# A change to a kernel

A Trainium2 kernel in raw Bass. Each change is traced through the code before it is run; then its result is given, and at the end why.

## The inputs

From the reference program:

~~~python
D_MODEL = 1024
BATCH = 1
SEQ = 256
DEPTH = 2
EPS = 1e-6
SSD_HEAD_DIM = 64
SSD_INNER = D_MODEL
SSD_HEADS = SSD_INNER // SSD_HEAD_DIM
SSD_GROUPS = 2
SSD_STATE = 128
SSD_CONV = 4
SSD_CHUNK = 128
SSD_XBC = SSD_INNER + 2 * SSD_GROUPS * SSD_STATE
MLA_HEADS = D_MODEL // 128
MLA_NOPE = 128
MLA_ROPE = 64
MLA_V = 128
MLA_Q_LORA = D_MODEL // 2
MLA_KV_LORA = D_MODEL // 4
MLA_QBLOCK = 128
ROPE_THETA = 10000.0
GDN_HEAD_K = 128
GDN_HEAD_V = 128
GDN_V_HEADS = D_MODEL // GDN_HEAD_V
GDN_QK_HEADS = GDN_V_HEADS // 2
GDN_CONV = 4
GDN_CHUNK = 64
GDN_QK = GDN_QK_HEADS * GDN_HEAD_K
GDN_VW = GDN_V_HEADS * GDN_HEAD_V
GDN_QKV = 2 * GDN_QK + GDN_VW
N_BRANCH = 3
D_FF = 4 * D_MODEL
IN_SIZES = (SSD_INNER, SSD_XBC, SSD_HEADS, MLA_Q_LORA, MLA_KV_LORA, MLA_ROPE,
            GDN_QKV, GDN_VW, GDN_V_HEADS, GDN_V_HEADS, N_BRANCH * D_MODEL)
GRID_W = 64
CTX_LEN = 256
N_MIXERS = 2
NA_HEADS = 16
NA_HEAD_DIM = D_MODEL // NA_HEADS
WIN_H = 8
WIN_W = 16
HG_HEADS = 8
def setup_inputs(seed=0):
    out = dict(first_inputs(seed))
    for name, value in second_inputs(seed + 1).items():
        if name != "x":
            out[name + "_2"] = value
    return out
def setup_inputs(seed=0):
    import zlib
    import numpy as np
    out = dict(_drawn_inputs(seed))
    spreads = {}
    factors = {'ssd_conv_b': 5.538,
     'ssd_d': 5.605,
     'ssd_norm_g': 3.997,
     'mla_q_norm_g': 8.0,
     'mla_kv_norm_g': 8.0,
     'gdn_norm_g': 7.365,
     'norm1_g_2': 6.145,
     'norm2_g_2': 3.082,
     'na_q_gain_2': 8.0,
     'na_k_gain_2': 8.0,
     'na_rpb_2': 7.372,
     'hg_lower_2': 6.313,
     'hg_norm_g_2': 8.0}
    for name, (base, spread) in spreads.items():
        noise = np.random.default_rng([zlib.crc32(name.encode()), seed]).standard_normal(out[name].shape)
        drawn = base * np.exp(spread * noise) if base else spread * noise
        out[name] = jnp.asarray(drawn.astype(out[name].dtype))
    for name, factor in factors.items():
        out[name] = (out[name] * factor).astype(out[name].dtype)
    return out
~~~

## The kernel

This version passes the check below. Parts that the changes do not touch are left out, as marked.

~~~python
import numpy as np
import concourse.bass as bass
from concourse import mybir
from contextlib import ExitStack
F32 = mybir.dt.float32
F32R = mybir.dt.float32r
AHEAD = 2
POOL_EVERY = 3
I32 = mybir.dt.int32
ALU = mybir.AluOpType
ACT = mybir.ActivationFunctionType
AX = mybir.AxisListType
EPS = 1e-6
T = 256
NEG = -1e30
RAW = 3
HI = 4
SLOT = 1024
# ... lines 19 to 23 left out
MATS = {
# ... lines 25 to 30 left out
def spans(name):
    k, _, _, parts = MATS[name]
    kt = k // 128
# ... lines 34 to 41 left out
    out, at = {}, 0
# ... lines 43 to 46 left out
class Queue:
    def __init__(self, sem):
        self.sem, self.items, self.n, self.held = sem, [], 0, []
    def __call__(self, fn, waits, signal=True):
        waits = [*self.held, *waits]
        self.held = []
        self.items.append((fn, waits, signal))
# ... lines 54 to 56 left out
    def here(self):
        return (self.sem, self.n)
# ... lines 59 to 68 left out
class Elementwise(Queue):
    def tt(self, out, a, b, op, *w):
        return self(lambda e: e.tensor_tensor(out, a, b, op), w)
    def ts(self, out, a, s1, s2, op0, op1, *w):
        if op1 is None:
            return self(lambda e: e.tensor_scalar(out, a, s1, None, op0), w)
        return self(lambda e: e.tensor_scalar(out, a, s1, s2, op0, op1), w)
    def stt(self, out, a, s, b, op0, op1, *w):
        return self(lambda e: e.scalar_tensor_tensor(out=out, in0=a, scalar=s, in1=b, op0=op0, op1=op1), w)
    def cp(self, out, a, *w):
        return self(lambda e: e.tensor_copy(out, a), w)
# ... lines 80 to 83 left out
    def fill(self, out, v, *w):
        return self(lambda e: e.memset(out, v), w)
    def scan(self, out, a, b, *w):
        return self(lambda e: e.tensor_tensor_scan(out, a, b, 0.0, ALU.mult, ALU.add), w)
    def pick(self, out, mask, data, *w):
        return self(lambda e: e.copy_predicated(out, mask, data), w)
class Scalar(Queue):
    def act(self, out, a, func, *w, bias=None, scale=1.0, acc=None):
        def fn(e):
            kw = {}
            if bias is not None:
                kw["bias"] = bias
            if acc is not None:
                kw["accum_out"] = acc
            return e.activation(out, a, func, scale=scale, **kw)
        return self(fn, w)
    def cp(self, out, a, *w):
        return self(lambda e: e.activation(out, a, ACT.Copy), w)
class Tensor(Queue):
    holds = 0
    def mm(self, parts, *w):
        self.holds = self.holds + sum(1 if p[1].dtype == F32R else 2 for p in parts)
        for i, (out, l, r, start, stop) in enumerate(parts):
            t = self(lambda e, o=out, l=l, r=r, s=start, p=stop: e.matmul(o, l, r, start=s, stop=p),
                     w if i == 0 else (), signal=i == len(parts) - 1)
        return t
    def tr(self, parts, ident, *w):
        self.holds += len(parts)
        for i, (out, a) in enumerate(parts):
            t = self(lambda e, o=out, a=a: e.transpose(o, a, ident), w if i == 0 else (),
                     signal=i == len(parts) - 1)
        return t
class Machine:
    def __init__(self, nc, ctx, d, plan):
        self.nc, self.ctx, self.d = nc, ctx, d
        self.plan_known = plan is not None
        self.pe, self.dv, self.ac, self.po = (
            c(self.sem(n)) for c, n in ((Tensor, "pe"), (Elementwise, "dv"), (Scalar, "ac"), (Elementwise, "po")))
        self.sp = Queue(self.sem("sp"))
        self.spseen = []
        self.ps = self.pb("ps", [128, 8, 512])
        self.bfree = [[] for _ in range(8)]
        self.bheld = [False] * 8
        self.bi = 0
        base = (nc.sbuf_base + 31) // 32 * 32
        self.slab = self.sb("slab", [128, ARENA])
        self.ring = self.sb("ring", [128, (2 * RAW + HI) * SLOT])
        self.home = base
        self.names = 0
        self.raw = [self.ring[:, i * SLOT:(i + 1) * SLOT] for i in range(2 * RAW)]
# ... lines 134 to 139 stand in the diff
        self.hfree = [[] for _ in range(HI)]
        self.units = 0
        self.highs = 0
        self.plan, self.starts, self.unit_of = [], [], []
        for chunk in plan or []:
            self.planned(chunk)
        self.asked = []
        self.ready = []
        self.flip = 0
        self.extra = []
    def sem(self, n):
        return self.ctx.enter_context(self.nc.semaphore("s_" + n))
    def sb(self, n, shape, dt=F32):
        return self.ctx.enter_context(self.nc.sbuf_tensor(n, shape, dt))
    def pb(self, n, shape):
        return self.ctx.enter_context(self.nc.psum_tensor(n, shape, F32))
    def rounded(self, at, n):
        self.names += 1
        t = self.nc.alloc_sbuf_tensor_at(f"r{self.names}", [128, n], F32R, offset=self.home + 4 * at)
        return t[:, 0:n]
    def mark(self, n):
        if self.plan_known:
            MARKS.append((n, self.pe.holds))
    def bank(self):
        b = self.bi
        self.bi = (b + 1) % 8
        assert not self.bheld[b]
        self.bheld[b] = True
        return b, self.bfree[b]
    def give(self, b, *tokens):
        self.bfree[b] = list(tokens)
        self.bheld[b] = False
    def barrier(self):
        now = [q.here() for q in (self.pe, self.dv, self.ac, self.po)]
        for q in (self.pe, self.dv, self.ac, self.po):
            q.held = list(now)
        self.extra = list(now)
    def dma(self, out, src, sem, waits=(), count=[0]):
        self.sp.items.append((lambda e: e.dma_start(out, src).then_inc(sem, 16), list(waits), False))
    def planned(self, chunk):
        if chunk[2] % 2 == 0:
            self.starts.append(len(self.plan))
        else:
            assert self.plan[-1] == (*chunk[:2], chunk[2] - 1)
        self.unit_of.append(len(self.starts) - 1)
        self.plan.append(chunk)
    def fetch(self):
        name, layer, c = self.plan[self.starts[self.units]]
        s = self.units % RAW
        src = self.d[name][layer, c // 2]
        at = 2 * s * SLOT
        self.dma(self.ring[:, at:at + src.shape[1]], src, self.rsem[s], self.rfree[s])
        self.units += 1
    def prepare(self):
        p = len(self.ready)
        name, layer, c = self.plan[p]
        while self.units <= self.unit_of[p]:
            self.fetch()
        cols = MATS[name][2]
        parts = spans(name)
        lo_, hi_ = parts[c % len(parts)]
        n = (hi_ - lo_) * cols
        u = self.unit_of[p]
        s, got = u % RAW, (self.rsem[u % RAW], 16 * (u // RAW + 1))
        i = 2 * s + c % 2
        raw = self.raw[i][:, 0:n]
        kn = lambda v: v.rearrange("p (k n) -> p k n", n=cols)
# ... lines 207 to 213 stand in the diff
        q = self.po if self.highs % POOL_EVERY == 0 else self.dv
        t = q.tt(lo, raw, hi.bitcast(F32), ALU.subtract, t, got)
        self.ready.append(((kn(hi), kn(lo)), t, s, h))
    def weight(self, name, layer, c):
        i = len(self.asked)
        self.asked.append((name, layer, c))
        if not self.plan_known:
            self.planned((name, layer, c))
        while c % 2 == 0 and self.units < min(self.unit_of[i] + RAW, len(self.starts)):
            self.fetch()
        while len(self.ready) < min(i + 1 + AHEAD, len(self.plan)):
            self.prepare()
        return self.ready[i]
    def done(self, w, token):
        self.rfree[w[2]] = [token]
        if w[3] is not None:
            self.hfree[w[3]] = [token]
    def splits(self, dst, src, ws):
        out = []
        for i in range(0, src.shape[1], 2):
            t = self.split([v[:, i:i + 2, 0:src.shape[2]] for v in dst], src[:, i:i + 2, :], *ws)
            out += [t, t]
        return out
    def norm(self, src, dst, n, inv, gain, shift, lhs, rs, sq, eps, ws):
        nt = src.shape[1]
        b, fr = self.bank()
        for i in range(0, nt, 2):
            t = self.ac.act(sq[:, i:i + 2, 0:n], src[:, i:i + 2, :], ACT.Square, *ws[i + 1])
            tm = self.pe.mm([(self.ps[:, b, 0:n], lhs, sq[:, i + k, 0:n], i + k == 0, i + k == nt - 1) for k in range(2)], t, *fr)
        o = rs[:, 0, 0:n]
        t = self.ac.act(o, self.ps[:, b, 0:n], ACT.Ln, tm, bias=eps, scale=inv)
        self.give(b, t)
        tr = self.ac.act(o, o, ACT.Exp, t, scale=-0.5)
# ... lines 247 to 265 left out
    def lin(self, *args):
        for _ in self.lins(*args):
            pass
    def lins(self, name, layer, chunks, x, n, evac, w):
        cols = MATS[name][2]
        rows = spans(name)
        per = 512 // n
        tiles = [(c, j) for c in chunks for j in range(cols // 128)]
        wt = None
        for g in range(0, len(tiles), per):
            group = tiles[g:g + per]
            b, fr = self.bank()
            for jj, (c, j) in enumerate(group):
                o = self.ps[:, b, jj * n:(jj + 1) * n]
                cs = slice(j * 128, (j + 1) * 128)
                for r, (k0, k1) in enumerate(rows):
                    if j == 0:
                        wt = self.weight(name, layer, c * len(rows) + r)
                    (wh, wl), tok, _, _ = wt
                    parts = [(o, a[:, k - k0, cs], v[:, k, 0:n], k == 0 and i == 0,
                              k == rows[-1][1] - 1 and i == 2) for k in range(k0, k1)
                             for i, (a, v) in enumerate(((wh, x[0]), (wh, x[1]), (wl, x[0])))]
                    if g + jj == 0:
                        for k in range(k0, k1):
                            t = self.pe.mm(parts[3 * (k - k0):3 * (k - k0) + 3], tok, *fr, w[k])
                    else:
                        t = self.pe.mm(parts, tok, *fr)
                    if j == cols // 128 - 1:
                        self.done(wt, t)
            out = self.ps[:, b, 0:len(group) * n].rearrange("p (a n) -> p a n", n=n)
            self.give(b, *evac(g, len(group), out, t))
            if (tiles[g][0] * len(rows) // 2) != (((tiles[g + per][0]) * len(rows)) // 2 if g + per < len(tiles) else -1):
                yield
    def fill(self, *jobs):
        for job in jobs:
            next(job, None)
    def finish(self, job):
        for _ in job:
            pass
    def lint(self, name, layer, chunks, x, blocks, evac, *w):
# ... lines 306 to 327 stand in the diff
    def stats(self, src, nt, per, n, inv, lhs, rs, sq, eps, *w):
        t = self.ac.act(sq[:, 0:nt, 0:n], src, ACT.Square, *w)
        groups = nt // per
        pb = 512 // n
        for g in range(0, groups, pb):
            m = min(pb, groups - g)
            b, fr = self.bank()
            tm = self.pe.mm([(self.ps[:, b, j * n:(j + 1) * n], lhs, sq[:, (g + j) * per + k, 0:n], k == 0,
                              k == per - 1) for j in range(m) for k in range(per)], t, *fr)
            o = rs[:, g:g + m, 0:n]
# ... lines 338 to 345 stand in the diff
    def __init__(self, m):
        self.m, self.t, self.at, self.top = m, m.slab, 0, 0
    def pair(self, kt, n):
        out = []
        for _ in range(2):
            ap = self(kt * n)
            out.append(self.m.rounded(self.at - kt * n, kt * n).rearrange("p (k n) -> p k n", k=kt))
        return out
    def __call__(self, *dims):
        n = int(np.prod(dims))
        ap = self.t[:, self.at:self.at + n]
        self.at += n
        assert self.at <= ARENA, self.at
# ... lines 359 to 363 left out
def modulation(M, S):
    t0 = M.ac.act(S["silc"], S["cvec"], ACT.Silu, *S["tx"])
    def piece(layer, g):
        b, fr = M.bank()
        for j in range(2):
            w, tok, s, h = M.weight("ada", layer, 2 * g + j)
            t = M.pe.mm([(M.ps[:, b, 2 * j:2 * j + 2], w[:, k, :], S["silc"][:, k, :], k == 0, k == 7) for k in range(8)],
                        tok, t0, *fr)
            M.done((w, tok, s, h), t)
        t = M.dv.tt(S["mods"][layer][:, 2 * g:2 * g + 2, :], M.ps[:, b, 0:4].rearrange("p (a b) -> p a b", b=2),
                    bc(S["vec2"][layer][0]["adab"][:, 2 * g:2 * g + 2].unsqueeze(2), [128, 2, 2]), ALU.add, t, *S["tx"])
        M.give(b, t)
    def pieces(layer):
        for g in range(24):
            piece(layer, g)
            yield
    S["ada"] = [pieces(0), pieces(1)]
def first_block(M, A, S):
    pe, dv, ac, po, ps = M.pe, M.dv, M.ac, M.po, M.ps
    C, x = S["c"], S["x"]
    ident = C["ident"]
    ones = C["ones"]
    one = ones[:, 0:1]
    eps = S["eps"]
    tx = S["tx"]
    base = A.at
    ang, kk, r, pos = A(T), A(T), A(T), A(T)
    v0, _ = S["vec1"]
# ... lines 392 to 406 left out
    A.at = base
    M.barrier()
    for layer in range(2):
        V, tv = S["vec1"] if layer == 0 else S["vec1b"]
        base = A.at
        xn = A.pair(8, T)
        mixed, gate, y, sq = (A(8, T) for _ in range(4))
        rs = A(8, T)
        keep = A.at
        ada = S["ada"][0]
# ... lines 417 to 419 left out
        def gates(chunk, dst, tokens):
            def eg(i, m, p, t):
                tokens[:] = [ac.act(dst[:, i:i + m, :], p, ACT.Sigmoid, t)]
                return tokens
# ... lines 424 to 429 left out
        def branch_out(yop, ty, wname, gate, tg, first, ms=None):
            M.mark("  out " + wname)
            ts = []
            def eo(i, m, p, t):
# ... lines 434 to 436 left out
                t2 = dv.tt(mixed[:, i:i + m, :], mixed[:, i:i + m, :], gate[:, i:i + m, :], ALU.add, t1)
                if ms is not None:
                    t2 = M.split([v[:, i:i + m, :] for v in ms], mixed[:, i:i + m, :], t2)
# ... lines 440 to 444 left out
        def conv(pad, dst, wname, tz, after):
            wv = V[wname]
            def ev(i0, m, p, t):
                tc = ac.cp(pad[:, i0:i0 + m, 3:3 + T], p, t)
                ts = [dv.ts(dst[:, i, :], pad[:, i, 0:T], wv[:, 4 * i:4 * i + 1], None, ALU.mult, None, tc, tz)
                      for i in range(i0, i0 + m)]
                for j in range(1, 4):
                    ts = [dv.stt(dst[:, i, :], pad[:, i, j:j + T], wv[:, 4 * i + j:4 * i + j + 1], dst[:, i, :],
# ... lines 453 to 457 left out
        sm, sp, sa, sb_, sc = A(2, 32), A(2, 24), A(2, 24), A(2, 24), A(2, 24)
# ... lines 459 to 470 left out
        tk = dv.ts(smask.rearrange("p (a b) -> p a b", a=2), sa, 0.01, None, ALU.is_lt, None, te)
# ... lines 472 to 476 left out
        b, fr = M.bank()
        P = ps[:, b, 0:48].rearrange("p (a b) -> p a b", a=2)
        Q = ps[:, b, 64:144].rearrange("p (a b) -> p a b", a=5)
        parts = []
# ... lines 481 to 487 left out
        t1 = ac.cp(cum, P, tm)
        t2 = ac.cp(tot[:, 0:4, 0:8], Q[:, 0:4, 0:8], tm)
# ... lines 490 to 498 left out
        tz = po.fill(pad[:, :, 0:3], 0.0)
# ... lines 500 to 502 left out
        job = M.lins("win", layer, range(0, 16), xn, T, conv(pad, acc, "gw", tz, silu), txn)
# ... lines 504 to 508 left out
        tk = dv.tt(acc[:, 4:8, :], acc[:, 4:8, :], rs[:, 4:8, :], ALU.mult, t)
        M.finish(job)
        A.at = top
# ... lines 512 to 514 left out
        M.barrier()
# ... lines 516 to 518 left out
        AT, X, XT = (A(16, 128) for _ in range(3))
        Y = mixed.rearrange("p a (b c) -> p (a b) c", c=128)
# ... lines 521 to 533 left out
        for c in range(2):
            cs = slice(c * 128, c * 128 + 128)
            for g in range(2):
# ... lines 537 to 541 left out
                D = Y[:, p0:p0 + 4, :]
# ... lines 543 to 597 left out
        M.barrier()
# ... lines 599 to 626 left out
        M.barrier()
        M.mark("gdn rhs")
        kd, kbg = AT, Y
        eg = sc[:, :, 0:8]
# ... lines 631 to 719 left out
        M.barrier()
        A.at = top
        branch_out(o, ty, "wgo", gate1, tg1, True)
        M.barrier()
        A.at = keep
# ... lines 725 to 729 left out
        tz = po.fill(pad[:, :, 0:3], 0.0)
# ... lines 731 to 736 left out
        M.barrier()
        A.at = top
        lat = M.slab[:, ARENA - 8 * T:ARENA].rearrange("p (a b) -> p a b", a=8)
# ... lines 740 to 744 left out
        gjob = gates(13, gate, tg2)
# ... lines 746 to 840 left out
        M.barrier()
        A.at = keep
# ... lines 843 to 845 left out
        M.barrier()
        A.at = keep
# ... lines 848 to 850 left out
        q12, kT, vt = A(12, T), A(8, T), A(2, 1024)
# ... lines 852 to 854 left out
        tk = M.norm(lat[:, 4:6, :], kn, T, 1 / 256, lambda i, c: V["kn"][:, i:i + 1], None, ones, rs[:, 1:2, :],
                    sq[:, 4:6, :], eps, [tl] * 2)
# ... lines 857 to 872 left out
        M.barrier()
        M.mark("mla attn")
        scale = 192 ** -0.5
# ... lines 876 to 878 left out
        def scores(i, hp):
# ... lines 880 to 902 left out
            for j in range(2):
                te = ac.act(Pv[:, j, 0:nk], Pv[:, j, 0:nk], ACT.Exp, t1, bias=mx[:, k0 + j:k0 + j + 1],
                            scale=scale, acc=den[:, k0 + j:k0 + j + 1])
# ... lines 906 to 918 left out
        def mixed_values(i, hp):
# ... lines 920 to 922 left out
            td = dv.recip(den[:, k0:k0 + 2], den[:, k0:k0 + 2], got["e", i, hp])
# ... lines 924 to 938 left out
        gjob = gates(15, gate, tg3)
        steps = [(i, hp) for i in range(2) for hp in range(4)]
# ... lines 941 to 950 left out
        M.barrier()
        A.at = keep
# ... lines 953 to 962 left out
        A.at = keep
        hid = A.pair(32, T)
        thid = []
        tmp = [A(2, T) for _ in range(3)]
        free = [[] for _ in range(3)]
        def up(i, m, p, t):
# ... lines 969 to 971 left out
            t2 = dv.tt(f, f, f, ALU.mult, t1, txn[-1])
# ... lines 973 to 977 left out
        tx = [dv.here()]
        A.at = base
        M.barrier()
    base = A.at
    sq, rs = A(8, T), A(8, T)
    t = M.stats(x, 8, 8, T, 1 / 1024, ones, rs, sq, eps, *tx)
    t = dv.tt(x, x, bc(rs[:, 0:1, :], [128, 8, T]), ALU.mult, t)
    t = dv.tt(x, x, bc(S["vec1"][0]["fn"].unsqueeze(2), [128, 8, T]), ALU.mult, t)
    A.at = base
    M.barrier()
    return t
def second_block(M, A, S, tx0):
    pe, dv, ac, po, ps = M.pe, M.dv, M.ac, M.po, M.ps
    C, x = S["c"], S["x2"]
    ident, ones, eps = C["ident"], C["ones"], S["eps"]
    LAT, CTX = slice(0, 256), slice(256, 512)
    cases = (LAT, CTX)
    tx = [tx0, *S["tx"]]
    for layer in range(2):
        V, tv = S["vec2"][layer]
        last = layer == 1
        base = A.at
        M.mark("ada")
        mod, A1, A2 = S["mods"][layer], A(8, 2), A(8, 2)
        h = A.pair(8, 512)
        early = A.at
        tmp = A(6144)
        sq = tmp[:, 0:4096].rearrange("p (a b) -> p a b", a=8)
        rs = tmp[:, 4096:6144].rearrange("p (a b) -> p a b", a=4)
        keep = A.at
        M.finish(S["ada"][layer])
        tmod = dv.here()
        for dst, g, off in ((A1, "n1", 8), (A2, "n2", 32)):
# ... lines 1011 to 1017 stand in the diff
                    for case in range(n // 256):
# ... lines 1019 to 1029 stand in the diff
            den, mx = A(8, 16), A(8, 16)
# ... lines 1031 to 1037 stand in the diff
            for src, gain, f in ((q, "qg", 0.125), (k, "kg", 1.0)):
                for g in range(2):
                    s4 = slice(4 * g, 4 * g + 4)
# ... lines 1041 to 1046 stand in the diff
            M.mark("na attn")
            bias = sq
            oF = h
            tpf, ttf = [[] for _ in range(4)], [[] for _ in range(4)]
            tbw = [[], []]
            bt = {}
            tof, got = [], {}
            def scores(i, hp):
                qs = slice(128 * i, 128 * i + 128)
                lat = i < 2
                ks = slice(0, 512) if lat else CTX
                k0 = 0 if lat else 256
                bs = (hp // 4) % 2
                bv = bias[:, 4 * bs:4 * bs + 4, :].rearrange("p a (b c) -> p (a b) c", c=256)
                if lat and hp % 4 == 0:
                    M.dma(bv, M.d["rpb"][i, bs], S["bsem"][bs], [*tbw[bs], first])
                    bt[bs] = (S["bsem"][bs], 16 * (i + 1))
                banks = []
                for j in range(2):
                    r = slice(64 * j, 64 * j + 64)
                    b, fr = M.bank()
                    banks.append((b, pe.mm([(ps[:, b, k0:512], q[r, hp, qs], k[r, hp, ks], True, True)], *fr, *w)))
                for j in range(2):
# ... lines 1070 to 1073 left out
                    if lat:
                        t1 = dv.tt(Pv[:, LAT], ps[:, b, LAT], bv[:, hd % 8, :], ALU.add, t, bt[bs], *tpf[s])
                        t2 = ac.cp(Pv[:, CTX], ps[:, b, CTX], t1, *tpf[s])
                        M.give(b, t1, t2)
# ... lines 1078 to 1100 left out
            def mixed_values(i, hp):
# ... lines 1102 to 1104 left out
                td = dv.recip(den[:, i, 2 * hp:2 * hp + 2], den[:, i, 2 * hp:2 * hp + 2], *te)
                b, fr = M.bank()
                parts = []
                for j in range(2):
                    hd = 2 * hp + j
                    parts += [(ps[:, b, 64 * j:64 * j + 64], PT4[:, hd % 4, kb * 128:kb * 128 + 128],
                               vt[:, kb, 64 * hd:64 * hd + 64], kb == blocks[0], kb == 3) for kb in blocks]
                t = pe.mm(parts, *[got["p", i, 2 * hp + j] for j in range(2)], *tvv, *fr)
                for j in range(2):
                    ttf[(2 * hp + j) % 4] = [t]
                t = dv.tt(ot[:, 128 * hp:128 * hp + 128].rearrange("p (a b) -> p a b", a=2),
                          ps[:, b, 0:128].rearrange("p (a b) -> p a b", a=2),
                          bc(den[:, i, 2 * hp:2 * hp + 2].unsqueeze(2), [128, 2, 64]), ALU.mult, t, td, *tof)
                M.give(b, t)
                if hp == 7:
                    for g in range(2):
                        b, fr = M.bank()
                        t1 = pe.tr([(ps[:, b, j * 128:j * 128 + 128], ot[:, 512 * g + j * 128:512 * g + j * 128 + 128])
                                    for j in range(4)], ident, t, *fr)
                        tof.append(t1)
                        M.give(b, M.split([v[:, 4 * g:4 * g + 4, 128 * i:128 * i + 128] for v in oF],
                                          ps[:, b, :].rearrange("p (a b) -> p a b", a=4), t1))
            first = pe.here()
            steps = [(i, hp) for i in range(4) for hp in range(8)]
            for n in range(len(steps) + 2):
                if n < len(steps):
                    scores(*steps[n])
                if 1 <= n <= len(steps):
# ... lines 1133 to 1138 stand in the diff
            M.lin("no", 0, range(8), oF, 512, onto_x(16, 512), [to] * 8)
            n = 512
        else:
            q, vt = A(8, 256), A(4, 1024)
            B, K = A(8, 512), A(8, 512)
# ... lines 1144 to 1151 stand in the diff
            t = dv.tt(lb.rearrange("p (a b) -> p a b", a=2), hl.rearrange("p (a b) -> p a b", a=2),
                      bc(mm_.unsqueeze(1), [128, 2, 16]), ALU.subtract, t)
            t = ac.act(lb, lb, ACT.Exp, t)
            t = dv.tt(mm_, lb[:, 0:16], lb[:, 16:32], ALU.add, t)
            t = dv.recip(mm_, mm_, t)
            t = dv.tt(lb.rearrange("p (a b) -> p a b", a=2), lb.rearrange("p (a b) -> p a b", a=2),
                      bc(mm_.unsqueeze(1), [128, 2, 16]), ALU.mult, t)
            t = dv.tt(mm_, lb[:, 0:16], lb[:, 16:32], ALU.add, t)
            t = dv.tt(mm_, mm_, lb[:, 0:16], ALU.subtract, t)
            tlb = dv.ts(p0_, mm_, -1.0, 1.0, ALU.mult, ALU.add, t)
# ... lines 1162 to 1170 stand in the diff
                E, Qt, Kt = (tmp[:, 2048 * i:2048 * i + 2048] for i in range(3))
                E3, Q3, K3 = (v.rearrange("p (a b) -> p a b", a=8) for v in (E, Qt, Kt))
                def ef(i, m, p, t, dr=dr):
                    t1 = ac.act(B[:, i:i + m, :], p, ACT.Sigmoid, t, tmask)
                    t2 = ac.act(K[:, i:i + m, :], p, ACT.Sigmoid, t, scale=-1.0)
# ... lines 1176 to 1197 stand in the diff
                kd = K3.rearrange("p a (b c) -> p a b c", b=2)
                for j in range(0, 8, 2):
                    b, fr = M.bank()
                    t = pe.tr([(ps[:, b, (2 * a + c) * 128:(2 * a + c) * 128 + 128],
                                K[:, j + a, 256 + 128 * c:384 + 128 * c]) for a in range(2) for c in range(2)], ident, tkd, *fr)
                    t = M.copy(Kt[:, 256 * j:256 * j + 512], ps[:, b, :], t)
                    M.give(b, t)
                    b, fr = M.bank()
                    t = pe.mm([(ps[:, b, 128 * a:128 * a + 128], kd[:, j + a, c, :],
                                vt[:, 2 + c, 128 * (j + a):128 * (j + a) + 128], c == 0, c == 1)
# ... lines 1208 to 1216 stand in the diff
                    t = pe.mm([(ps[:, b, (2 * a + c) * 128:(2 * a + c) * 128 + 128], K[:, j + a, 128 * c:128 * c + 128],
                                q[:, j + a, 128 * c:128 * c + 128], True, True) for a in range(2) for c in range(2)],
                              tk, tqg, *fr)
                    Pq = ps[:, b, :].rearrange("p (a c t) -> p a c t", a=2, c=2)
                    for c in range(2):
                        dst_ = AA[:, j:j + 2, c, 128 * c:128 * c + 128]
# ... lines 1223 to 1282 stand in the diff
                    else:
# ... lines 1284 to 1304 stand in the diff
        tmp2 = [A(per, n) for _ in range(3 * (2 // per))]
        free = [[] for _ in tmp2]
        ta_ = [None] * len(tmp2)
        thid = []
        def up(i, m, p, t):
            c, r = i // 4, i % 4
            s = (c * (2 // per) + (r % 2) // per) % len(tmp2)
            f = tmp2[s]
            if r < 2:
                ta_[s] = ac.act(f, p, ACT.Silu, t, *free[s])
                return [ta_[s]]
# ... lines 1316 to 1320 left out
        M.lin("fi", layer, range(44), h, n, up, th)
        M.lin("fo", layer, range(8), hid, n, onto_x(40, n), thid)
        tx = [dv.here()]
        A.at = base
        M.barrier()
    return tx[0]
def self_neg_max(dv, out, src, w):
    return dv(lambda e: e.tensor_reduce(out, src, AX.X, ALU.max, negate=True), w)
def program(nc, d, out, plan=None):
    with ExitStack() as ctx:
        M = Machine(nc, ctx, d, plan)
        x2 = M.sb("x2", [128, 8, 512])
        cst = M.sb("cst", [128, len(CONSTS), 128])
        o1, n1 = offsets(VEC1)
# ... lines 1335 to 1339 left out
        eps = M.sb("eps", [128, 1])
# ... lines 1341 to 1348 left out
        tx = [(sx, 16 * 7), te]
        C = {k: cst[:, i, :] for i, k in enumerate(CONSTS)}
        vec = lambda v, o, l: {k: v[:, l, a:b] for k, (a, b) in o.items()}
        S = {"c": C, "x": x2[:, :, 0:256], "x2": x2[:, :, :], "eps": eps[:, :], "tx": tx, "pos": posi[:, :],
             "cos": trig[:, 0:T], "sin": trig[:, T:2 * T], "trig": trig[:, :], "vec1": (vec(v1, o1, 0), tx), "vec1b": (vec(v1, o1, 1), tx),
             "vec2": [(vec(v2, o2, l), tx) for l in range(2)], "cvec": cvec[:, :, :], "silc": silc[:, :, :], "mods": [mods[:, l, :, :] for l in range(2)],
             "bsem": [M.sem("b0"), M.sem("b1")], "isem": M.sem("im"),
# ... lines 1356 to 1364 left out
        M.sp.items.append((lambda e: e.wait_ge(so, 16), [], False))
        block = ctx.enter_context(nc.Block())
        @block.sync
        def _(e):
            M.sp.play(e)
        @block.tensor
        def _(e):
            M.pe.play(e)
        @block.vector
        def _(e):
            M.dv.play(e)
        @block.scalar
        def _(e):
            M.ac.play(e)
        @block.gpsimd
        def _(e):
# ... lines 1381 to 1383 left out
ARENA = 34688
# ... lines 1385 to 1398 left out
    k, n, c, parts = MATS[name]
# ... lines 1400 to 1406 left out
def cols(v):
# ... lines 1408 to 1478 left out
~~~

## The check

Each version is built for the chip and then run in the instruction-level simulator with its race detector on. The run must end, and the outputs must be finite and agree with the reference within bounds. A version can fail by a data race, a semaphore race, a deadlock, NaN or inf, wrong values, a read of memory that it has not written, or a refusal by the build. The simulator fills memory that was never written with NaN and refuses most reads of bytes that still belong to an earlier tile.

## Change 1, to the kernel above

~~~diff
--- before.py
+++ after.py
@@ -134,6 +134,8 @@
         at = ARENA
         self.low = [self.rounded(at + i * SLOT, SLOT) for i in range(2 * RAW)]
         at += 2 * RAW * SLOT
+        self.lows2 = [self.rounded(ARENA + 2 * i * SLOT, 2 * SLOT) for i in range(RAW)]
+        self.highs2 = [self.rounded(at + 2 * i * SLOT, 2 * SLOT) for i in range(HI // 2)]
         self.high = [self.rounded(at + i * SLOT, SLOT) for i in range(HI)]
         self.rsem = [self.sem(f"raw{i}") for i in range(RAW)]
         self.rfree = [[] for _ in range(RAW)]
@@ -207,7 +209,7 @@
         if name == "ada":
             self.ready.append((kn(raw), got, s, None))
             return
-        h = self.highs % HI
+        h = 2 * (u % 2) + c % 2
         self.highs += 1
         hi, lo = self.high[h][:, 0:n], self.low[i][:, 0:n]
         t = self.ac.cp(hi, raw, got, *self.hfree[h])
@@ -306,22 +308,29 @@
         k_, _, cols, _ = MATS[name]
         kt = k_ // 128
         at = 0
-        for c in chunks:
-            wt = self.weight(name, layer, c)
-            (wh, wl), tok, _, _ = wt
+        both = 2 if cols == 128 else 1
+        for c in range(chunks[0], chunks[-1] + 1, both):
+            ws = [self.weight(name, layer, c + i) for i in range(both)]
+            toks = [v[1] for v in ws]
+            (wh, wl), _, unit, h = ws[0]
+            if both == 2:
+                pair = lambda v: v.rearrange("p (c k n) -> p k c n", c=2, k=kt)
+                wh, wl = pair(self.highs2[h // 2]), pair(self.lows2[unit])
             for m in range(blocks):
-                for c0 in range(0, cols, 512):
-                    n = min(512, cols - c0)
+                for c0 in range(0, both * cols, 512):
+                    n = min(512, both * cols - c0)
                     b, fr = self.bank()
                     parts = []
+                    o = self.ps[:, b, 0:n]
                     for k in range(kt):
                         for i, (a, v) in enumerate(((x[0], wh), (x[0], wl), (x[1], wh))):
-                            parts.append((self.ps[:, b, 0:n], a[:, k, m * 128:m * 128 + 128], v[:, k, c0:c0 + n],
-                                          k == 0 and i == 0, k == kt - 1 and i == 2))
-                    t = self.pe.mm(parts, tok, *fr, *w)
-                    self.give(b, *evac(m, at + c0, self.ps[:, b, 0:n], t))
-            self.done(wt, t)
-            at += cols
+                            v = v[:, k, :, :] if both == 2 else v[:, k, c0:c0 + n]
+                            parts.append((o, a[:, k, m * 128:m * 128 + 128], v, k == 0 and i == 0, k == kt - 1 and i == 2))
+                    t = self.pe.mm(parts, *toks, *fr, *w)
+                    self.give(b, *evac(m, at + c0, o, t))
+            for v in ws:
+                self.done(v, t)
+            at += both * cols
     def copy(self, out, src, *w):
         self.flip ^= 1
         return self.ac.cp(out, src, *w) if self.flip else self.dv.cp(out, src, *w)
@@ -338,8 +347,8 @@
             t1 = self.ac.act(o, self.ps[:, b, 0:m * n].rearrange("p (a n) -> p a n", a=m), ACT.Ln, tm,
                              bias=eps, scale=inv)
             self.give(b, t1)
-            last = self.ac.act(o, o, ACT.Exp, t1, scale=-0.5)
-        return last
+        o = rs[:, 0:groups, 0:n]
+        return self.ac.act(o, o, ACT.Exp, t1, scale=-0.5)
 def bc(ap, shape):
     return ap.to_broadcast(shape)
 class Arena:
@@ -1011,7 +1020,8 @@
             tmod = dv.stt(dst, mod[:, off:off + 8, :], 1.0, bc(V[g].unsqueeze(2), [128, 8, 2]), ALU.add, ALU.mult, tmod)
         def modulated(Am, off, n, w):
             return M.norm(x[:, :, 0:n], h, n, 1 / 1024, lambda i, c: Am[:, i, c:c + 1], lambda i, c: mod[:, off + i, c:c + 1],
-                          ones, rs, sq, eps, [w] * 8)
+                          ones, rs, sq, eps, w)
+        tnew = []
         def onto_x(goff, n):
             def ev(i, m, p, t):
                 for j in range(m):
@@ -1019,11 +1029,11 @@
                         s = cases[case]
                         t1 = dv.stt(x[:, i + j, s], p[:, j, s], mod[:, goff + i + j, case:case + 1], x[:, i + j, s],
                                     ALU.mult, ALU.add, t)
+                    tnew.append([t1])
                 return [t1]
             return ev
         M.mark("mod1")
-        th = modulated(A1, 0, 512, [*tx, tmod])
-        M.barrier()
+        th = modulated(A1, 0, 512, [[*tx, tmod]] * 8)
         if layer == 0:
             q, k, vt = A(8, 512), A(8, 512), A(4, 1024)
             P4, PT4, ot = A(4, 512), A(4, 512), A(1024)
@@ -1031,7 +1041,7 @@
             M.lin("nqkv", 0, range(8), h, 512, lambda i, m, p, t: [M.copy(q[:, i:i + m, :], p, t)], th)
             M.lin("nqkv", 0, range(8, 16), h, 512, lambda i, m, p, t: [M.copy(k[:, i:i + m, :], p, t)], th)
             tqk = [ac.here(), dv.here()]
-            M.lint("nqkv", 0, range(16, 24), h, 4, lambda m, c0, p, t: [M.copy(vt[:, m, c0:c0 + 128], p, t)], th[-1])
+            M.lint("nqkv", 0, range(16, 24), h, 4, lambda m, c0, p, t: [M.copy(vt[:, m, c0:c0 + 256], p, t)], th[-1])
             tvv = [ac.here(), dv.here()]
             M.mark("na norm")
             w = tqk
@@ -1041,6 +1051,7 @@
                     t = M.stats(src[:, s4, :], 4, 1, 512, 1 / 64, C["bd64"], rs, sq, eps, *w)
                     t = dv.tt(src[:, s4, :], src[:, s4, :], rs, ALU.mult, t)
                     w = [t]
+                    M.fill(*[S["ada"][1]] * 3)
                 t = dv.ts(src, src, V[gain], f, ALU.mult, ALU.mult, t)
                 w = [t]
             M.barrier()
@@ -1133,6 +1144,8 @@
                     turned(*steps[n - 1])
                 if n >= 2:
                     mixed_values(*steps[n - 2])
+                if n % 2:
+                    M.fill(S["ada"][1])
             to = dv.here()
             M.barrier()
             M.mark("na out")
@@ -1144,8 +1157,16 @@
             St, AA = A(8, 128), A(8, 2, 256)
             masks = S["trig"][:, 0:480]
             lb, p0_, mm_ = A(32), A(16), A(16)
+            g_ = M.slab[:, early - 8192:early - 4096].rearrange("p (a b) -> p a b", a=8)[:, :, CTX]
+            tgg = []
+            def eg(i, m, p, t):
+                tgg[:] = [ac.act(g_[:, i:i + m, :], p, ACT.Silu, t)]
+                return tgg
+            gjob = M.lins("hin", 0, range(16, 24), h, 256, eg, th)
+            sets = [[tmp[:, 1024 * (3 * i + j):1024 * (3 * i + j + 1)].rearrange("p (a b) -> p a b", a=4) for j in range(3)]
+                    for i in range(2)]
             Mu = masks[:, :].bitcast(mybir.dt.uint8).rearrange("p (a b) -> p a b", b=128)
-            M.dma(tmp[:, 0:1920], M.d["imask"], S["isem"], M.extra)
+            M.dma(tmp[:, 0:1920], M.d["imask"], S["isem"], [th[-1]])
             tmask = dv.cp(masks.bitcast(mybir.dt.uint8), tmp[:, 0:1920], (S["isem"], 16))
             hl = V["hl"]
             t = dv.tt(mm_, hl[:, 0:16], hl[:, 16:32], ALU.max, *tv)
@@ -1162,9 +1183,10 @@
             LB, OM = mm_, p0_
             M.lin("hin", 0, range(8), h, 256, lambda i, m, p, t: [ac.act(q[:, i:i + m, :], p, ACT.Silu, t)], th)
             tqg = ac.here()
-            M.lint("hin", 0, range(8, 16), h, 4, lambda m, c0, p, t: [M.copy(vt[:, m, c0:c0 + 128], p, t)], th[-1])
+            M.lint("hin", 0, range(8, 16), h, 4, lambda m, c0, p, t: [M.copy(vt[:, m, c0:c0 + 256], p, t)], th[-1])
             tvv = [ac.here(), dv.here()]
             ta0 = po.fill(AA, 0.0)
+            tz = po.fill(tmp[:, 1920:6144], 0.0, th[-1])
             o1 = ones[:, 0:1]
             for dr in range(2):
                 M.mark("hg proj")
@@ -1176,22 +1198,30 @@
                     for j in range(i, i + m):
                         d = 8 * dr + j
                         dv.ts(B[:, j, :], B[:, j, :], OM[:, d:d + 1], LB[:, d:d + 1], ALU.mult, ALU.add, t1, tlb)
-                        dv.ts(K[:, j, :], K[:, j, :], OM[:, d:d + 1], None, ALU.mult, None, t2, tlb)
+                        tef.append(dv.ts(K[:, j, :], K[:, j, :], OM[:, d:d + 1], None, ALU.mult, None, t2, tlb))
                     return [t2]
-                M.lin("hin", 0, range(24 + 8 * dr, 32 + 8 * dr), h, 512, ef, th)
-                t = dv.ts(B, B, 1e-19, None, ALU.max, None, dv.here())
-                tk = t
-                t = ac.act(B, B, ACT.Ln, t)
+                tef = []
+                job = M.lins("hin", 0, range(24 + 8 * dr, 32 + 8 * dr), h, 512, ef, th)
                 rev = slice(None, None, -1)
-                for j in range(8):
-                    lat, ctx = B[:, j, LAT], B[:, j, CTX]
-                    if dr:
-                        lat = lat[:, ::-1]
-                    else:
-                        ctx = ctx[:, ::-1]
-                    on = bc(o1, [128, 256])
-                    dv.scan(lat, on, lat, t)
-                    tsn = dv.scan(ctx, on, ctx, t)
+                def sums(j0):
+                    s4 = slice(j0, j0 + 4)
+                    t = dv.ts(B[:, s4, :], B[:, s4, :], 1e-19, None, ALU.max, None, tef[-1])
+                    t = ac.act(B[:, s4, :], B[:, s4, :], ACT.Ln, t)
+                    for j in range(j0, j0 + 4):
+                        lat, ctx = B[:, j, LAT], B[:, j, CTX]
+                        if dr:
+                            lat = lat[:, ::-1]
+                        else:
+                            ctx = ctx[:, ::-1]
+                        on = bc(o1, [128, 256])
+                        dv.scan(lat, on, lat, t)
+                        tsn = dv.scan(ctx, on, ctx, t)
+                    return tsn
+                M.fill(*[job] * 3)
+                sums(0)
+                M.finish(job)
+                tk = tef[-1]
+                tsn = sums(4)
                 src, dst = (slice(257, 512), slice(256, 511)) if dr == 0 else (slice(256, 511), slice(257, 512))
                 t = ac.act(E3[:, :, 0:255], B[:, :, src], ACT.Exp, tsn)
                 tkd = dv.tt(K[:, :, dst], K[:, :, dst], E3[:, :, 0:255], ALU.mult, t, tk)
@@ -1208,9 +1238,8 @@
                                for a in range(2) for c in range(2)], t, *tvv, *fr)
                     tst = ac.cp(St[:, j:j + 2, :], ps[:, b, 0:256].rearrange("p (a b) -> p a b", a=2), t)
                     M.give(b, tst)
-                tuse = [t]
                 Bl, Kl = B[:, :, LAT], K[:, :, LAT]
-                tA = [ta0]
+                use = [[t, tsn, tkd], [t, tsn, tkd]]
                 M.mark("hg levels")
                 for j in range(0, 8, 2):
                     b, fr = M.bank()
@@ -1223,60 +1252,91 @@
                         if dr == 0:
                             t1 = dv.pick(dst_, bc(Mu[:, 14:15, :], [128, 2, 128]), Pq[:, :, c, :], t, tmask, ta0)
                         else:
-                            t2 = dv.tt(E3[:, j:j + 2, 128 * c:128 * c + 128], Pq[:, :, c, :], bc(ident.unsqueeze(1), [128, 2, 128]), ALU.mult, t, *tuse)
-                            t1 = dv.tt(dst_, dst_, E3[:, j:j + 2, 128 * c:128 * c + 128], ALU.add, t2)
+                            own = sets[j // 4][0][:, j % 4:j % 4 + 2, 128 * c:128 * c + 128]
+                            t2 = dv.tt(own, Pq[:, :, c, :], bc(ident.unsqueeze(1), [128, 2, 128]), ALU.mult, t, *use[j // 4])
+                            t1 = dv.tt(dst_, dst_, own, ALU.add, t2)
                     M.give(b, t1)
-                tdd = t1
-                for lv in range(8):
+                    use[j // 4].append(t1)
+                td, tq2, tk2, prod = [None, None], [None, None], [None, None], {}
+                def sides(v, hf):
+                    v = v.rearrange("p a (n r) -> p a n r", r=2 * hf)
+                    left, right = v[:, :, :, 0:hf], v[:, :, :, hf:2 * hf]
+                    return (right, left) if dr == 0 else (left, right)
+                def decays(lv, i):
                     hf = 1 << lv
                     mid = hf - 1 if dr == 0 else hf
-                    nb_ = 256 // (2 * hf)
-                    b4 = Bl.rearrange("p a (n r) -> p a n r", r=2 * hf)
-                    e4 = E3.rearrange("p a (n r) -> p a n r", r=2 * hf)
-                    mb = bc(b4[:, :, :, mid:mid + 1], [128, 8, nb_, hf])
-                    left, right = slice(0, hf), slice(hf, 2 * hf)
-                    qside, kside = (right, left) if dr == 0 else (left, right)
-                    dv.tt(e4[:, :, :, qside], b4[:, :, :, qside], mb, ALU.subtract, tsn, tdd, *tuse)
-                    t = dv.tt(e4[:, :, :, kside], mb, b4[:, :, :, kside], ALU.subtract)
-                    t = ac.act(E, E, ACT.Exp, t)
-                    tq_ = po.tt(Q3, q, E3, ALU.mult, t, tqg, *tuse)
-                    tk_ = dv.tt(K3, Kl, E3, ALU.mult, t, tk, *tuse)
-                    tdd = tq_
-                    tuse = []
+                    Bh, E3 = Bl[:, 4 * i:4 * i + 4, :], sets[i][0]
+                    mb = bc(Bh.rearrange("p a (n r) -> p a n r", r=2 * hf)[:, :, :, mid:mid + 1], [128, 4, 256 // (2 * hf), hf])
+                    (eq, ek), (bq, bk) = sides(E3, hf), sides(Bh, hf)
+                    dv.tt(eq, bq, mb, ALU.subtract, tsn, *use[i])
+                    t = dv.tt(ek, mb, bk, ALU.subtract)
+                    td[i] = ac.act(E3, E3, ACT.Exp, t)
+                def scaled(lv, i):
+                    hf = 1 << lv
+                    E3, Q3, K3 = sets[i]
+                    (eq, ek), (qq, _), (_, kk) = sides(E3, hf), sides(Q3, hf), sides(K3, hf)
+                    tq2[i] = po.tt(qq, sides(q[:, 4 * i:4 * i + 4, :], hf)[0], eq, ALU.mult, td[i], tqg, tz, *use[i])
+                    tk2[i] = (po if lv % 2 else dv).tt(kk, sides(Kl[:, 4 * i:4 * i + 4, :], hf)[1], ek, ALU.mult, td[i], tk, tz, *use[i])
+                def between(lv, i):
+                    _, Q3, K3 = sets[i]
+                    prod[lv, i] = []
                     if lv < 7:
-                        mk = bc(Mu[:, 7 * dr + lv:7 * dr + lv + 1, :], [128, 2, 128])
-                        for j in range(0, 8, 2):
+                        for j in range(0, 4, 2):
                             b, fr = M.bank()
                             t = pe.mm([(ps[:, b, (2 * a + c) * 128:(2 * a + c) * 128 + 128], K3[:, j + a, 128 * c:128 * c + 128],
                                         Q3[:, j + a, 128 * c:128 * c + 128], True, True) for a in range(2) for c in range(2)],
-                                      tq_, tk_, *fr)
+                                      tq2[i], tk2[i], *fr)
+                            prod[lv, i].append((b, t))
+                    else:
+                        sb_, tb_ = (0, 1) if dr == 0 else (1, 0)
+                        b, fr = M.bank()
+                        t = pe.mm([(ps[:, b, a * 128:a * 128 + 128], K3[:, a, 128 * sb_:128 * sb_ + 128],
+                                    Q3[:, a, 128 * tb_:128 * tb_ + 128], True, True) for a in range(4)], tq2[i], tk2[i], *fr)
+                        prod[lv, i].append((b, t))
+                    use[i] = [t, tq2[i], tk2[i]]
+                def placed(lv, i):
+                    last_ = None
+                    for n_, (b, t) in enumerate(prod[lv, i]):
+                        j = 4 * i + 2 * n_
+                        if lv < 7:
+                            mk = bc(Mu[:, 7 * dr + lv:7 * dr + lv + 1, :], [128, 2, 128])
                             Pq = ps[:, b, :].rearrange("p (a c t) -> p a c t", a=2, c=2)
                             for c in range(2):
-                                t1 = dv.pick(AA[:, j:j + 2, c, 128 * c:128 * c + 128], mk, Pq[:, :, c, :], t, tmask, ta0)
-                            M.give(b, t1)
-                    else:
-                        sb_, tb_ = (0, 1) if dr == 0 else (1, 0)
-                        for j in range(0, 8, 4):
-                            b, fr = M.bank()
-                            t = pe.mm([(ps[:, b, a * 128:a * 128 + 128], K3[:, j + a, 128 * sb_:128 * sb_ + 128],
-                                        Q3[:, j + a, 128 * tb_:128 * tb_ + 128], True, True) for a in range(4)], tq_, tk_, *fr)
-                            t1 = dv.cp(AA[:, j:j + 4, sb_, 128 * tb_:128 * tb_ + 128],
-                                       ps[:, b, :].rearrange("p (a t) -> p a t", a=4), t, ta0)
-                            M.give(b, t1)
-                    tuse = [t, tdd]
-                t = ac.act(E3, Bl, ACT.Exp, tsn, *tuse, tk_)
-                tq_ = dv.tt(Q3, q, E3, ALU.mult, t)
+                                last_ = dv.pick(AA[:, j:j + 2, c, 128 * c:128 * c + 128], mk, Pq[:, :, c, :], t, tmask, ta0)
+                        else:
+                            sb_, tb_ = (0, 1) if dr == 0 else (1, 0)
+                            last_ = dv.cp(AA[:, j:j + 4, sb_, 128 * tb_:128 * tb_ + 128],
+                                          ps[:, b, :].rearrange("p (a t) -> p a t", a=4), t, ta0)
+                        M.give(b, last_)
+                    return last_
+                steps = [(lv, i) for lv in range(8) for i in range(2)]
+                decays(*steps[0])
+                for n_ in range(17):
+                    if n_ < 15:
+                        decays(*steps[n_ + 1])
+                    if n_ < 16:
+                        scaled(*steps[n_])
+                        between(*steps[n_])
+                    if n_ > 0:
+                        t1 = placed(*steps[n_ - 1])
+                    if dr and n_ % 2:
+                        M.fill(gjob)
+                tq_ = []
+                for i in range(2):
+                    E3, Q3, _ = sets[i]
+                    t = ac.act(E3, Bl[:, 4 * i:4 * i + 4, :], ACT.Exp, tsn, *use[i])
+                    tq_.append(dv.tt(Q3, q[:, 4 * i:4 * i + 4, :], E3, ALU.mult, t))
                 O = x[:, :, CTX]
                 for j in range(0, 8, 2):
                     b, fr = M.bank()
                     parts = []
                     for a in range(2):
                         oo = ps[:, b, 256 * a:256 * a + 256]
-                        parts.append((oo, St[:, j + a, :], Q3[:, j + a, :], True, dr == 0))
+                        parts.append((oo, St[:, j + a, :], sets[j // 4][1][:, (j + a) % 4, :], True, dr == 0))
                         if dr:
                             parts += [(oo, vt[:, c, 128 * (j + a):128 * (j + a) + 128], AA[:, j + a, c, :], False, c == 1)
                                       for c in range(2)]
-                    t = pe.mm(parts, tq_, tst, *([t1] if dr else []), *fr)
+                    t = pe.mm(parts, *tq_, tst, *([t1] if dr else []), *fr)
                     P = ps[:, b, :].rearrange("p (a b) -> p a b", a=2)
                     if dr == 0:
                         to = dv.cp(O[:, j:j + 2, :], P, t)
@@ -1284,21 +1344,15 @@
                         to = dv.tt(O[:, j:j + 2, :], O[:, j:j + 2, :], P, ALU.add, t)
                     M.give(b, to)
                 M.barrier()
-            g_ = B.rearrange("p a b -> p (a b)")[:, 0:2048].rearrange("p (a b) -> p a b", a=8)
-            M.lin("hin", 0, range(16, 24), h, 256, lambda i, m, p, t: [ac.act(g_[:, i:i + m, :], p, ACT.Silu, t)], th)
-            tqg = ac.here()
             t = M.stats(O, 8, 1, 256, 1 / 128, ones, S["rs8"](A, AA), sq, eps, to)
             t = dv.tt(O, O, S["rs8"](A, AA), ALU.mult, t)
-            to = dv.stt(O, O, V["hn"], g_, ALU.mult, ALU.mult, t, tqg)
-            M.barrier()
+            to = dv.stt(O, O, V["hn"], g_, ALU.mult, ALU.mult, t, *tgg)
             os_ = [v[:, :, 0:256] for v in h]
             M.lin("ho", 0, range(8), os_, 256, onto_x(16, 256), M.splits(os_, O, [to]))
             n = 256
-        M.barrier()
         A.at = keep
         M.mark("ffn2")
-        th = modulated(A2, 24, n, [dv.here()])
-        M.barrier()
+        th = modulated(A2, 24, n, tnew)
         A.at = early
         hid = A.pair(22, n)
         per = 512 // n
~~~

### Trace

1. Hunks in order:
   - `lows2`/`highs2` alias the low and high slots.
   - `h` becomes `2 * (u % 2) + c % 2`.
   - `lint` takes two 128-column chunks per bank.
   - `stats` runs one final Exp.
   - `modulated` takes a list of lists, and `tnew` is new.
   - Barriers go after both `modulated` calls and before the second one.
   - vt evacuations widen to 256.
   - `ada[1]` pieces are filled in layer 0.
   - `g_`, `gjob`, `sets` and `tz` appear, and the imask DMA waits on `th[-1]`.
   - `tef`/`sums` split the scans.
   - The levels are pipelined over two half sets, with one-sided Q3/K3 writes.
   - The tail loses its late gate projection and barriers.

2. Aliases. `low[i]` stands at ARENA + i*1024, `lows2[s]` at ARENA + 2s*1024, so it covers low 2s and 2s+1. `highs2[h//2]` covers high 2(h//2) and the next. For unit u, h is 2(u%2) or that plus 1, and `ws[0]` has c even, so `highs2[u % 2]` is right. With kt=8, cols=128 a chunk fills all 1024 words, and "(c k n)" matches. The chunks start at 16 and 8, both even. Both producer tokens are in `toks`. Output is 256 fp32, half a bank. MATS is left out, so first-block `lint` calls with 128 columns cannot be checked.

3. Can a high slot be reused before `done`? `weight(i)` prepares through i+2. For i the first chunk of unit u, i+2 is the first of u+1, whose slot was last used by i-2, already done. In the paired `lint`, `weight(i+1)` prepares i+3 in the other parity, last held by i-1. With one ada unit between u and u+2, the chunk with the same slot is prepared only at ada's `weight(i+2)`, after `done(i)`. Jobs yield at unit boundaries. Consecutive single-chunk units would break this, but none is printed.

4. Raw slots. `fetch` reaches unit u+2, whose slot belonged to u-1, released by its last `done`. The imask DMA blocks later fetches on SP, but `th[-1]` needs only the norm and weight preparations queued earlier, whose fetches precede it. No cycle appears.

5. `stats`. Each group's Ln is on ScalarE, and the last `t1` counts behind all earlier ones. `rs[:, 0:groups, 0:n]` is 4x512 in "na norm" and 8x256 for O. All of it was written by Ln. In the final `stats` of the first block groups=1. Closed.

6. `tnew`. Layer 0, n=512: m=1, eight calls, eight entries. Layer 1, n=256: m=2, four calls, two entries each, eight. `norm` indexes `ws[i + 1]` for i=0,2,4,6, up to 7. A pair shares its call's tokens or waits on the later, and VectorE's count covers the earlier. The list is new in each layer.

7. Barriers removed around `modulated`. Could the norm overwrite h while "no" or "ho" reads it? h is rewritten after the statistics matmul, which waits on squares of tiles 6 and 7, whose updates waited on the last output matmul. Could `hid` overwrite sq and rs too soon? The first "fi" group waits on every `w[k]`, so the first `up` follows all eight `th` tokens. The norm's hidden lines feed those tokens. In layer 0 `stats` writes sq after `tqk`, which follows the "nqkv" matmuls that wait on `th`.

8. Ada fills. Four calls of three pieces give 12, then odd n in 0..33 gives 17 more, and 24 suffice. Each piece gives its bank back. Layer 1 takes `dv.here()` after `finish`, which covers the writes to mods[1].

9. imask DMA. It writes tmp 0:1920, sq tiles 0 to 3, waiting on `th[-1]` only. Is every earlier reader of those bytes covered? The statistics matmuls are, through rs. The normalisation and split readers are in lines 247 to 265, left out. If all ends on VectorE and ScalarE in order, the last token covers them. If halves alternate to GpSimd, it might not. Not decidable from the printed lines. The same holds for `tz`.

10. `tz` fills 1920:6144, and ScalarE later writes E3[:, :, 0:255], touching 1920:2047, waiting on `tsn`. Is `tz` before it? At least six "hin" chunks are prepared after `tz`, and every third subtract is on `po`. Its count lies beyond `tz`, and the matmul waits on it, then the sigmoids, `tef`, `tsn`. `tmask` precedes on VectorE. Closed.

11. `g_` is the CTX columns of h's high half: early-8192 is the start of the pair, stride 512. Last reads of CTX are the dr=1 projections, finished on PE before `gjob` is filled. `gjob` reads columns 0:256 only. Odd `n_` gives eight fills for four groups. `splits` later writes LAT only. `tgg` holds the last Silu token.

12. `sums`. Three fills emit chunks 0 to 5, and tiles 0 to 3 are ready for `sums(0)`. `tef[-1]` is a VectorE count beyond the B updates. `sums(4)` follows `finish`. `tk = tef[-1]` covers K.

13. Levels. The sets occupy 0:3072 and 3072:6144. Initial `use` holds PE's last state matmul, `tsn` and `tkd`. n_=0: `decays(0,1)` on set 1, `scaled(0,0)`. n_=1: `decays(1,0)` waits on `use[0]` from `between(0,0)`, namely the matmul and both products, so E3, Q3 and K3 are free. n_=15: no decay, level 7 on set 1. n_=16: only `placed`. Banks: at most four held, and `gjob` takes the next, free one.

14. Unwritten sides. A level writes only Q's side and K's side, but the matmul reads whole 128 blocks. Bytes were all written: 0:1920 by the DMA, the rest by `tz`, later by E, Kt and earlier levels. A stale token column affects only its own row or column of the product, and the mask picks the written pairs. Level 7 with dr=0 reads K3 block 0 and Q3 block 1, both fully written. Values stay bounded since exponents are at most zero.

15. Final part. Exp waits on `use[i]`, so PE has finished with Q3 and both multiplies with E3. `*tq_` carries both halves, and `sets[j // 4][1][:, (j + a) % 4, :]` picks the right heads. GpSimd touches only SBUF. The per-`dr` barrier stays.

16. Weighing: the riskiest new access is the imask DMA into sq behind `th[-1]`, whose cover depends on unprinted norm lines. The one-sided Q3/K3 reads close with `tz` and the masks. No printed line shows a fault, so the forecast is that the version should pass, with a data race as the likeliest alternative.

Verdict before the run: it passes the check (chance of passing: 75 in 100).

### Result

The version read memory that it had not written, or went out of bounds.

~~~text
RuntimeError: Attempt to read data for sbuf tensor r10_58 (id: 17) accessed memory that's potentially conflicting with
  - r12_60 (line 160, 
~~~

## Trying a fix

The message says that a read of r10_58 touched bytes conflicting with r12_60; line 160, printed for r12_60 before the cut, is the allocation in `rounded`. `low` takes names 1 to 6, `lows2` 7 to 9, `highs2` 10 and 11, `high` 12 to 15. So r10 is `highs2[0]` and r12 is `high[0]`, on the same bytes. `prepare` writes `hi` through `high[h]`, then the paired `lint` reads `wh` through `highs2[h // 2]`, the first operand of each accumulation. The bytes still belong to r12. The two added allocation lines, with the paired read through them, set it off. Each byte must be written and read through one tensor. `lows2` against `low` has the same slip. Slicing single slots from the wide tensors serves every user and keeps the pairing.

~~~diff
--- before.py
+++ after.py
@@ -133,9 +133,9 @@
         self.raw = [self.ring[:, i * SLOT:(i + 1) * SLOT] for i in range(2 * RAW)]
         at = ARENA
-        self.low = [self.rounded(at + i * SLOT, SLOT) for i in range(2 * RAW)]
+        self.lows2 = [self.rounded(at + 2 * i * SLOT, 2 * SLOT) for i in range(RAW)]
+        self.low = [self.lows2[i // 2][:, i % 2 * SLOT:(i % 2 + 1) * SLOT] for i in range(2 * RAW)]
         at += 2 * RAW * SLOT
-        self.lows2 = [self.rounded(ARENA + 2 * i * SLOT, 2 * SLOT) for i in range(RAW)]
         self.highs2 = [self.rounded(at + 2 * i * SLOT, 2 * SLOT) for i in range(HI // 2)]
-        self.high = [self.rounded(at + i * SLOT, SLOT) for i in range(HI)]
+        self.high = [self.highs2[i // 2][:, i % 2 * SLOT:(i % 2 + 1) * SLOT] for i in range(HI)]
         self.rsem = [self.sem(f"raw{i}") for i in range(RAW)]
         self.rfree = [[] for _ in range(RAW)]
~~~

Each single slot is now a slice of the wide tensor that the paired matmul reads, at the same address, so the conflict closes for high and low slots alike. No bytes are added. The low tensors still overlay `ring`, as before; this needs ownership to be kept by byte, which one `ring` over six low tensors already required. The remaining risk is a later fault this read hid, likeliest a race of the imask DMA with unprinted norm lines. Chance of passing: 77 in 100.

The patched version failed with a data race.

~~~text
RaceCondition: Single-core race (core 0)
WRITE(slab) without proper synchronization with prior op WRITE(slab) which is DVE instruction #1762, but this WRITE is only synchronized with DVE instructions through #1761.
Prior Instruction I-23491 : DVE CopyPredicated out=[dt.float32@slab_set+29728:[[34688, 128], [512, 2], [1, 128]]] in=[dt.uint8@trig_set:[[2048, 128], [0, 2], [1, 128]], dt.float32@ps_set+1024:[[4096, 128], [256, 2], [1, 128]]]  update:S[s_dv]++1
Current Instruction I-23509 : DVE CopyPredicated out=[dt.float32@slab_set+29728:[[34688, 128], [512, 2], [1, 128]]] in=[dt.uint8@trig_set+128:[[2048, 128], [0, 2], [1, 128]], dt.float32@ps_set+3072:[[4096, 128], [256, 2], [1, 128]]]  update:S[s_dv]++1
~~~

### A second try, on top of the first

The first cause held and its fault is gone; a race that it hid now shows. With dr 0, the prior write, DVE #1762, is a level 0 pick (mask offset 0, bank 2). The current one is the level 1 pick (offset 128, bank 6) two steps later, into the same AA block. `placed` for step k-2 is issued in iteration k-1, after `decays` for step k. In odd levels both products stand on `po`, behind `td` alone, so the matmul for step k counts no pick of step k-2. Counts reach only #1761, likely the level 0 K product ordered before step 1's matmul. The old loop had each K product on `dv` after the picks. Each pick must wait for the last one of its half; that covers all levels.

~~~diff
--- before.py
+++ after.py
@@ -1259,4 +1259,5 @@
                     use[j // 4].append(t1)
                 td, tq2, tk2, prod = [None, None], [None, None], [None, None], {}
+                put = [[], []]
                 def sides(v, hf):
                     v = v.rearrange("p a (n r) -> p a n r", r=2 * hf)
@@ -1303,5 +1304,5 @@
                             Pq = ps[:, b, :].rearrange("p (a c t) -> p a c t", a=2, c=2)
                             for c in range(2):
-                                last_ = dv.pick(AA[:, j:j + 2, c, 128 * c:128 * c + 128], mk, Pq[:, :, c, :], t, tmask, ta0)
+                                last_ = dv.pick(AA[:, j:j + 2, c, 128 * c:128 * c + 128], mk, Pq[:, :, c, :], t, tmask, ta0, *put[i])
                         else:
                             sb_, tb_ = (0, 1) if dr == 0 else (1, 0)
@@ -1309,4 +1310,5 @@
                                           ps[:, b, :].rearrange("p (a t) -> p a t", a=4), t, ta0)
                         M.give(b, last_)
+                    put[i] = [last_]
                     return last_
                 steps = [(lv, i) for lv in range(8) for i in range(2)]
~~~

Every pick now waits for a VectorE count that includes all picks of the previous level in its half. That count comes earlier in the same queue, so no cycle arises. Level 0 is already ordered behind the diagonal writes through `use`, and the level 7 copy writes a block that no pick touches. The E3, Q3 and K3 reuses recount as closed. What remains is a fault later in the levels or in the tail, where unprinted lines still matter. Chance of passing: 82 in 100.

The patched version passed the check.

The patched version passed, which confirms both patches together; it was not run on a chip. The second patch adds the missing order at levels 1, 3 and 5; at levels 2, 4 and 6 its wait is redundant, because `tk2` already follows the earlier picks on `dv`. Two statements were loose. "behind `td` alone": both products also wait on `*use[i]`, which holds no pick. "Each byte must be written and read through one tensor": `ring` and `low` share bytes; the paired matmul's read must use the last writer's tensor.

## Why change 1 failed

Two rules decide the case. The first is the check's own: it refuses most reads of bytes that still belong to another tensor. Before the change the paired reader did not exist; `lint` read the very `wh` and `wl` views that `prepare` had written. Slicing `low` and `high` from the wide tensors leaves addresses and waits as they were, so that patch satisfies the check and cures no hardware fault. The Trainium skill's SBUF page says an operand is a start address with step and count pairs. The alias gives the same address, and `toks` carries both producers' tokens.

The second rule is about order. Two VectorE writes of the same bytes need a wait that counts the first or an explicit drain between them, because queue order alone does not satisfy the race detector. The run does not show that a chip would misorder the two picks, which stand several VectorE instructions apart in one queue. The old loop got this count through `tk_`. The change kept that path only for even levels, through `(po if lv % 2 else dv)`.

The trace in hindsight. Step 2 went wrong. It found that `low[i]` and `lows2[s]` cover the same addresses, concluded "so `highs2[u % 2]` is right", and closed on address, layout and tokens. It assumed that equal bytes are enough, without asking under which name they were written. The printed code showed it: each `rounded` call allocates under a fresh name, and no line writes `lows2` or `highs2`.

Step 13 missed the race. It followed E3, Q3, K3 and the banks through the pipeline, and never asked what orders one level's pick into `AA` behind the pick two steps earlier. `use[i]` holds the matmul and the two products, and `placed` returned a token that no later pick took.

Step 16 ranked the imask DMA as the riskiest new access and said that no printed line showed a fault. Both faults stood in printed lines. A data race was indeed waiting behind the alias, but at the picks, and the patched version passed with the DMA's wait unchanged.

To carry over. When a change adds a second allocated name over bytes that already have one, list for each name who writes it; in this simulator most reads of bytes through any name but their last writer's are refused, even when addresses and waits are right. When a loop is pipelined or an instruction moves to another engine, trace again the wait behind each repeated write of the output, not of the scratch tiles alone.
